# A change to a kernel

A Trainium2 kernel in raw Bass. Each change is traced through the code before it is run; then its result is given, and at the end why.

## The inputs

From the reference program:

~~~python
D_MODEL = 1024
BATCH = 1
SEQ = 512
DEPTH = 1
D_FF = 2816
D_PLE = 256
D_GMLP = D_MODEL
N_SGU_GROUPS = 4
CHUNK = 128
D_POOL = D_MODEL
POOL_WINDOWS = (2, 4, 8, 16)
N_POOL_GROUPS = len(POOL_WINDOWS)
D_IN = 2 * D_GMLP + D_POOL + 2 * D_MODEL
EPS = 1e-6
PLE_DIM = 256
D_MIX = D_MODEL
HEAD_DIM = 64
RMS_EPS = 1e-6
CONV_W = D_MIX // 4
CONV_K = 3
NSA_HEADS = 6
NSA_KV_HEADS = 2
NSA_GROUP = NSA_HEADS // NSA_KV_HEADS
NSA_W = NSA_HEADS * HEAD_DIM
NSA_KV_W = NSA_KV_HEADS * HEAD_DIM
CMP_BLOCK = 32
CMP_STRIDE = 16
SLC_BLOCK = 64
SLC_TOPK = 16
WIN = 512
Q_BLOCK = 128
FORCE_SCORE = 1e4
DIL_PAIRS = ((128, 1), (512, 4), (2048, 16))
DIL_HEADS_PER_PAIR = 2
DIL_HEADS = DIL_HEADS_PER_PAIR * len(DIL_PAIRS)
DIL_W = DIL_HEADS * HEAD_DIM
DIL_BLOCK = 128
IN_SIZES = ((CONV_W,) * 4
            + (NSA_W,) + (NSA_KV_W,) * 6
            + (NSA_HEADS * 3, NSA_W)
            + (DIL_W,) * 4)
D_IN_2 = sum(IN_SIZES)
_drawn_inputs = setup_inputs
def setup_inputs(seed=0):
    out = dict(first_inputs(seed))
    for name, value in second_inputs(seed + 1).items():
        if name != "x":
            out[name + "_2"] = value
    return out
def setup_inputs(seed=0):
    import zlib
    import numpy as np
    out = dict(_drawn_inputs(seed))
    spreads = {}
    factors = {'ffn1_pre_g': 4.346,
     'ffn1_post_g': 6.114,
     'mix_pre_g': 3.965,
     'sgu_norm_g': 23.774,
     'sgu_b': 8.0,
     'pool_scale': 6.094,
     'mix_post_g': 4.649,
     'ffn2_pre_g': 7.28,
     'ffn2_post_g': 8.0,
     'ple_pre_g': 8.0,
     'ple_post_g': 5.193,
     'norm_mix_2': 3.697,
     'conv_b_2': 34.098,
     'cmp_pe_2': 3.257,
     'p_2': 4.297,
     'w_ple_gate_2': 6.116,
     'w_ple_proj_2': 4.275}
    for name, (base, spread) in spreads.items():
        noise = np.random.default_rng([zlib.crc32(name.encode()), seed]).standard_normal(out[name].shape)
        drawn = base * np.exp(spread * noise) if base else spread * noise
        out[name] = __import__('jax').numpy.asarray(drawn.astype(out[name].dtype))
    for name, factor in factors.items():
        out[name] = (out[name] * factor).astype(out[name].dtype)
    return out
~~~

## The kernel

This version passes the check below. Parts that the changes do not touch are left out, as marked.

~~~python
from contextlib import ExitStack
import concourse.bass as bass
from concourse import mybir
F32 = mybir.dt.float32
F32R = mybir.dt.float32r
BF16 = mybir.dt.bfloat16
ALU = mybir.AluOpType
ACT = mybir.ActivationFunctionType
AX = mybir.AxisListType.X
T = 512
D = 1024
KD = D // 128
NEG = -1.0e30
EPS = 1e-6
SLOTS = 4
# ... lines 16 to 22 stand in the diff
    def event(self, key, by=1):
        self.n += by
        self.at[key] = self.n
        return self.sem, by
class Idle:
    def then_inc(self, sem, by):
        return self
class Engine:
    def __init__(self, e):
        self.e, self.met = e, {}
    def wait_ge(self, signal, key):
        if self.e and self.met.get(signal, 0) < signal.at[key]:
            self.met[signal] = signal.at[key]
            self.e.wait_ge(signal.sem, signal.at[key])
    def matmul(self, out, lhs, rhs, start, stop):
        return self.e.matmul(out, lhs, rhs, start=start, stop=stop) if self.e else Idle()
    def transpose(self, *a):
        return self.e.transpose(*a) if self.e else Idle()
    def activation(self, *a, **kw):
        return self.e.activation(*a, **kw) if self.e else Idle()
    def tensor_copy(self, *a):
        return self.e.tensor_copy(*a) if self.e else Idle()
    def tensor_tensor(self, *a):
        return self.e.tensor_tensor(*a) if self.e else Idle()
    def scalar_tensor_tensor(self, *a):
        return self.e.scalar_tensor_tensor(*a) if self.e else Idle()
    def tensor_scalar(self, *a):
        return self.e.tensor_scalar(*a) if self.e else Idle()
    def tensor_reduce(self, *a, **kw):
        return self.e.tensor_reduce(*a, **kw) if self.e else Idle()
    def reciprocal(self, *a):
        return self.e.reciprocal(*a) if self.e else Idle()
# ... lines 55 to 62 left out
    def dma_start(self, *a):
        return self.e.dma_start(*a) if self.e else Idle()
# ... lines 65 to 74 left out
def two_blocks(nc, A, out):
    ctx = ExitStack()
    with ctx:
        base, top = 16512, 229344
        place = {"at": base}
        def at(name, shape, dt, offset):
            return nc.alloc_sbuf_tensor_at(name, shape, dt, offset=offset)
        def sb(name, shape, dt):
            n = 1
            for s in shape[1:]:
                n *= s
            n *= 2 if dt == BF16 else 4
            o = place["at"]
            place["at"] = o + (n + 31) // 32 * 32
            assert place["at"] <= top, (name, place["at"] - top)
            return at(name, shape, dt, o), o
        h, _ = sb("h", [128, KD, T], F32)
        xh, _ = sb("xh", [128, KD, T], F32R)
        xl, _ = sb("xl", [128, KD, T], F32R)
        ah, ah_o = sb("ah", [128, KD, T], F32R)
        al, al_o = sb("al", [128, KD, T], F32R)
        bh, bh_o = sb("bh", [128, KD, T], F32R)
        bl, bl_o = sb("bl", [128, KD, T], F32R)
        f, f_o = sb("f", [128, KD, T], F32)
        raw, raw_o = sb("raw", [128, SLOTS, 1024], F32)
        wlo = at("wlo", [128, SLOTS, 1024], F32R, raw_o)
        whi, _ = sb("whi", [128, SLOTS, 1024], F32R)
        act_t, _ = sb("act_t", [128, 4, T], F32)
        tmp_t, _ = sb("tmp_t", [128, 4, T], F32)
        sq_t, _ = sb("sq_t", [128, 2, T], F32)
        rpre, _ = sb("rpre", [128, T], F32)
        rtok, _ = sb("rtok", [128, 4], F32)
        m_o = place["at"]
        place["at"] += 12 * 1024
        vnt, _ = sb("vnt", [128, 4, 256], F32)
# ... lines 110 to 116 stand in the diff
        md4, _ = sb("md4", [128, 2, 128], BF16)
        md16, _ = sb("md16", [128, 2, 128], BF16)
        mcmp, _ = sb("mcmp", [128, 4, 31], F32)
        eps, _ = sb("eps", [128, 1], F32)
        inv, _ = sb("inv", [128, 16], F32)
        gates, _ = sb("gates", [128, 4, 18], F32)
# ... lines 123 to 129 stand in the diff
        sgub = at("sgub", [128, 4, 128], F32, m_o + 10240)
        scr = at("scr", [128, 2, T], F32, bl_o)
        gate1 = at("gate1", [128, 4, T], F32, ah_o)
        sqf = at("sqf", [128, 2, 4, 2, 256], F32, f_o)
        acc = sqf[:, :, :, :, :].rearrange("p h b a c -> p h b (a c)")
# ... lines 135 to 156 left out
        w2s = at("w2s", [128, 2, 64], F32, bh_o + 26624 + 5408)
        dv = at("dv", [128, 4, 384], F32, ah_o)
        odil = at("odil", [128, 3, T], F32, m_o)
        nz = at("nz", [128, 3, T], F32, m_o + 6144)
        ptr = at("ptr", [128, 2, T], F32, f_o)
# ... lines 162 to 167 stand in the diff
        hs = [h[:, m, :] for m in range(KD)]
        fs = [f[:, m, :] for m in range(KD)]
        acts = [act_t[:, i, :] for i in range(4)]
        tmps = [tmp_t[:, i, :] for i in range(4)]
        sqs = [sq_t[:, i, :] for i in range(2)]
        every = []
        def signal(name):
            every.append(Signal(ctx.enter_context(nc.semaphore(name))))
            return every[-1]
        raw_in = [signal(f"raw_in{i}") for i in range(SLOTS)]
        x_in = [signal(f"x_in{i}") for i in range(4)]
        g_in, row_in = signal("g_in"), signal("row_in")
        ws_in, sgub_in, poolw_in, p_in = signal("ws_in"), signal("sgub_in"), signal("poolw_in"), signal("p_in")
        w1_in, w2_in, pe_in, out_done = signal("w1_in"), signal("w2_in"), signal("pe_in"), signal("out_done")
        unit_read, acc_done, turned = signal("unit_read"), signal("acc_done"), signal("turned")
        sum_done, spread_done, prep_mm = signal("sum_done"), signal("spread_done"), signal("prep_mm")
        f_turned = signal("f_turned")
        sgu_done, pooled_done = signal("sgu_done"), signal("pooled_done")
        score_done, p_turned, o_done = signal("score_done"), signal("p_turned"), signal("o_done")
        cmp_done = signal("cmp_done")
        w_hi, x_hi, squared, rooted = signal("w_hi"), signal("x_hi"), signal("squared"), signal("rooted")
        diag_act, activated, taken, exp_done = signal("diag_act"), signal("activated"), signal("taken"), signal("exp_done")
        pt_act, od_done, normed_act = signal("pt_act"), signal("od_done"), signal("normed_act")
        w_lo, x_lo, h_done, f_scaled = signal("w_lo"), signal("x_lo"), signal("h_done"), signal("f_scaled")
        r_done, diag_dve, rpre_done, mixed = signal("r_done"), signal("diag_dve"), signal("rpre_done"), signal("mixed")
        pt_dve, normed_dve = signal("pt_dve"), signal("normed_dve")
        scaled, h_summed = signal("scaled"), signal("h_summed")
        stored, nm_done, p_scaled = signal("stored"), signal("nm_done"), signal("p_scaled")
        const, gated_done, summed, pool_done = signal("const"), signal("gated_done"), signal("summed"), signal("pool_done")
        units = []
        plan = {}
        end_of = {}
# ... lines 200 to 206 left out
            def pieces(k0, n):
                o, got = 0, []
                for c0, c1 in parts:
                    src = w[row0 + k0 * 128:row0 + (k0 + n) * 128, c0:c1].rearrange("(k p) c -> p k c", p=128)
                    got.append((0, 128, 0, n, o, c1 - c0, src))
                    o += c1 - c0
                return got
# ... lines 214 to 223 left out
        def halves(name, w, nk, c0=0, cs=(0, 1)):
            for c in cs:
                add_units((name, c), plain(w, [(c0 + c * 512, c0 + c * 512 + 512)]), nk, 512, 3)
# ... lines 227 to 273 left out
        def wout_pieces(c0):
            def part(p0, p1, k, r0):
                return (p0, p1, k, 1, 0, 512, wout2[r0:r0 + p1 - p0, c0:c0 + 512].rearrange("p (k c) -> p k c", k=1))
            def pieces(k0, n):
                got = []
                for i, k in enumerate(out2_k[k0:k0 + n]):
                    if 2 <= k < 5:
                        got += [part(64 * g, 64 * g + 64, i, 256 + 192 * g + 64 * (k - 2)) for g in range(2)]
                    else:
                        got.append(part(0, 128, i, k * 128))
                return got
            return pieces
        for c in range(2):
# ... lines 287 to 295 stand in the diff
            r += n
        def col(name, m):
            return cols[:, colat[name] + m:colat[name] + m + 1]
        def tiles_of(hi, lo, key, n=KD, first=0):
            return [(hi[:, first + k, :], lo[:, first + k, :], (key, k)) for k in range(n)]
        XT = {s: tiles_of(xh, xl, s) for s in ("x0", "x1", "x2", "x3", "x4", "x5")}
        AT = {s: tiles_of(ah, al, s) for s in ("a", "y", "o")}
        BT = tiles_of(bh, bl, "b")
        PT = {s: tiles_of(bh, bl, s, 2, 4) for s in ("p", "p2")}
# ... lines 305 to 307 left out
        def along(group, tiles, ahead, background=None, pumps=(), hooks=None, leave=0):
            first, nk, _ = plan[group]
            for u in range(0, nk - 2 * leave, 2):
                ahead(first + u // 2)
                for ti in range(tiles):
                    if ti in pumps:
                        pump(background)
                    if hooks and (u, ti) in hooks:
                        hooks[u, ti]()
        pairs_dil = [(i, gi) for i in range(4) for gi in range(3)]
        pairs_sp = [(r_, i, b) for r_ in range(3) for i in range(4) for b in range(2)]
        DIL, PAIRS = 12, 36
# ... lines 320 to 332 left out
        def prob(n, j):
            if n < DIL:
                s = 2 * (n % 4) + j
                return (prb[:, s, :] if s < 4 else tmps[s - 4])[:, 0:blocks(n) * 128]
            return prb[:, 2 * (n % 2) + j, 0:blocks(n) * 128]
        def copied(n, j):
            return (pt_dve, (n, 1)) if j and n >= 6 else (pt_act, (n, 0))
        def t_bank(n, j):
# ... lines 341 to 347 stand in the diff
        def ft(i, c):
            return ftok[:, i, c * 512:(c + 1) * 512]
        def part(k, half):
            return hs[k][:, half * 256:(half + 1) * 256]
# ... lines 352 to 357 stand in the diff
            def ready(signal, key, half):
                pe.wait_ge(signal, (*key, half) if key[0] in HALVED else key)
            def gemm(group, x, tiles, by_token=False, order=None, pumps=(), hooks=None, ks=None, head=False, tail=False):
                first, nk, wid = plan[group]
# ... lines 362 to 367 left out
                for chunk in chunks:
                    halves_ = (0, 1) if len(chunk) == 2 and not by_token else (None,)
                    parts = [(m, half) for half in halves_ for m in order]
                    for pi, (m, half) in enumerate(parts):
                        for u in chunk:
                            n = first + u // 2
                            kn = min(2, nk - u)
# ... lines 375 to 381 stand in the diff
                                of = m // 2 if by_token else 1 if half is None else half
                                ready(x_hi, key, of)
                                for wi, xv in ((0, hi), (1, hi), (0, lo)):
                                    start = u + kk == 0 and wi == 0 and xv is hi and not half
# ... lines 386 to 390 left out
                                    else:
                                        c0, c1 = (0, T) if half is None else (256 * half, 256 * half + 256)
                                        t = pe.matmul(G[m][:, c0:c1], wv[wi][:, m * 128:(m + 1) * 128], xv[:, c0:c1], start, stop)
                                    if stop:
                                        t.then_inc(*acc_done.event((group, m)))
                                    elif xv is lo and kk == kn - 1 and pi == len(parts) - 1:
                                        t.then_inc(*unit_read.event(n))
# ... lines 398 to 425 left out
            def total(st, j, sq, first=False, end=False):
                if first and st in x0_after:
                    pe.wait_ge(rooted, x0_after[st])
                for i in range(4):
                    t = pe.matmul(X[0][:, i:i + 1], sq(i), ones[:, 0:1], first and i == 0, end and i == 3)
                t.then_inc(*sum_done.event((st, j)))
            def columns(tile):
                return lambda i: tile[:, i * 128:(i + 1) * 128]
            def spread(st):
                pe.wait_ge(r_done, st)
# ... lines 436 to 438 left out
            def pre_hooks(st):
                def sums():
                    pe.wait_ge(const, "ones")
                    if st == "s0":
                        pe.wait_ge(summed, (st, 7))
                        total(st, "acc", columns(acts[3]), True, True)
                    else:
                        pe.wait_ge(summed, (st, 0))
                        pe.wait_ge(h_summed, (st, 1))
                        total(st, "acc", lambda i: acc[:, i // 2, 0, (i % 2) * 128:(i % 2) * 128 + 128], True, True)
                def factor():
# ... lines 450 to 466 stand in the diff
                for g in range(4):
                    t = pe.transpose(X[2][:, g * 128:(g + 1) * 128], wsr[:, g, :], ident[:, :])
                t.then_inc(*prep_mm.event("ws"))
                yield
                yield
                yield
                for n, d in enumerate((4, 16)):
                    oh = scr[0:d, 1, n * 128:n * 128 + 128]
                    pe.wait_ge(const, ("onehot", n))
                    if n:
                        pe.wait_ge(scaled, ("md", 0))
                    pe.matmul(X[3][:, n * 128:n * 128 + 128], oh, oh, True, True).then_inc(*prep_mm.event(("onehot", n)))
                yield
            def ffn(name, x, post, hooks, pumps=(), head=False):
                for hf, (g0, g1) in enumerate(GROUPS):
                    for g in range(g0, g1):
                        gemm((name, "gu", g), x, 4, order=[0, 2, 1, 3], pumps=pumps if g else (),
                             hooks=hooks if g == 0 else None, head=head and g == 0)
# ... lines 485 to 788 left out
            for t_no, (name, m, n) in enumerate(tiles_in):
# ... lines 790 to 794 left out
                pe.wait_ge(w_lo, n)
                for k in range(KD):
                    hi, lo, _ = XT["x4"][k]
# ... lines 798 to 800 left out
                    if k == KD - 1:
                        t.then_inc(*acc_done.event(((name, m), 0)))
# ... lines 803 to 805 left out
            background.append(embed("p2", None))
            g_free[:] = [[(stored, tiles_in[-1 if m == len(tiles_in) % 2 - 1 or (m == 1 and len(tiles_in) % 2 == 0) else -2][0:2])]
                         for m in range(2)] + [[(pt_dve, (PAIRS - 1, 1))], [(mixed, ("ob", 1))]]
            for c in range(2):
# ... lines 810 to 839 stand in the diff
            def split_hi():
                n = split["n"]
                split["n"] += 1
                size = units[n][1] * units[n][2]
# ... lines 844 to 850 stand in the diff
            def operand(x, k, src):
                hi, _, key = x[k]
                act.activation(hi, src, ACT.Copy).then_inc(*x_hi.event(key))
            def square_f(st, c, i):
                n = 4 * c + i
                if n > 1:
                    act.wait_ge(squared, (st, (n - 2) // 4, (n - 2) % 4))
                act.activation(sqs[n % 2], ft(i, c), ACT.Square,
                               accum_out=(ss1 if c else ss0)[:, i:i + 1]).then_inc(*squared.event((st, c, i)))
            def norm_f(st, i, bias=None):
                act.wait_ge(squared, (st, 1, i))
                if bias is None:
                    act.wait_ge(scaled, (st, "bias"))
                act.activation(rpost[:, i:i + 1], ss1[:, i:i + 1], ACT.Sqrt, bias=bias0[:, i:i + 1] if bias is None else bias,
                               scale=1.0 / D).then_inc(*rooted.event((st, i)))
# ... lines 866 to 909 left out
            def start_hi(k):
                act.wait_ge(h_done, ("x0", k))
                act.wait_ge(scaled, "g")
                act.activation(xh[:, k, :], hs[k], ACT.Copy, scale=col("ffn1_pre_g", k)).then_inc(*x_hi.event(("x0", k)))
            def square(st, j, src, dst):
                act.activation(dst, src, ACT.Square).then_inc(*squared.event((st, j)))
            def pre_square(m):
                if m >= 3:
                    act.wait_ge(summed, ("s0", m - 2))
                square("s0", m, hs[m], sqs[m % 2] if m else acts[3])
            def root(st, key):
                act.wait_ge(sum_done, (st, key))
                act.activation(rtok[:, :], X[0][:, 0:4], ACT.Sqrt, bias=eps[:, 0:1], scale=1.0 / D).then_inc(*rooted.event(st))
            def sqrt_soon():
                act.wait_ge(const, "eps")
                act.activation(lnr[:, 0:1], eps[:, 0:1], ACT.Sqrt)
            def pre_hooks(st):
                def sums():
# ... lines 928 to 944 stand in the diff
                        if g or not first:
                            along((name, "gu", g), 4, ahead, background, pumps if g else (), hooks if g == 0 else None)
                        for p in range(2):
                            s = acts[2 * (g % 2) + p]
                            act.wait_ge(scaled, (name, g, p))
                            act.activation(s, s, ACT.Silu).then_inc(*activated.event((name, g, p)))
# ... lines 951 to 1199 left out
            for name, m, n in tiles_in:
# ... lines 1201 to 1215 left out
                if (name, m) == ("dz", 2):
                    for j in range(3):
                        act.wait_ge(stored, ("dz", j))
                        act.activation(acts[j], acts[j], ACT.Silu).then_inc(*activated.event(("dz", j)))
# ... lines 1220 to 1223 left out
            background.append(embed("p2"))
            for c in range(2):
                along(("out2", c), 4, ahead, background, (3,) if c else ())
                for m in range(4):
# ... lines 1228 to 1254 stand in the diff
            def split_lo():
                n = split["n"]
# ... lines 1257 to 1263 stand in the diff
                    split_lo()
            def operand(x, k, src):
                hi, lo, key = x[k]
                dve.wait_ge(x_hi, key)
                dve.tensor_tensor(lo, src, hi.bitcast(F32), ALU.subtract).then_inc(*x_lo.event(key))
            def operand_scaled(x, k, gain):
                hi, lo, key = x[k]
# ... lines 1271 to 1273 left out
            def turn(k):
                dve.wait_ge(turned, k)
                dve.tensor_copy(hs[k], X[k % 2][:, :]).then_inc(*h_done.event(("x0", k)))
            def inverse(st, src=None):
                dve.wait_ge(rooted, st)
                r = lnr if st == "ln" else rtok
                dve.reciprocal(r[:, :], r[:, :]).then_inc(*r_done.event(st))
            def pre_hooks(st):
                def sums():
                    inverse(st)
# ... lines 1284 to 1298 left out
                    dve.tensor_scalar(bias0, ss0, 1.0 / D, EPS, ALU.mult, ALU.add).then_inc(*scaled.event((st, "bias")))
# ... lines 1300 to 1371 left out
                    dve.wait_ge(spread_done, pre)
                    dve.tensor_copy(rpre[:, :], X[1][:, :]).then_inc(*rpre_done.event(pre))
            def prepare():
                yield
# ... lines 1376 to 1382 stand in the diff
                                      ALU.mult).then_inc(*scaled.event(("half", n)))
                yield
                dve.wait_ge(prep_mm, "ws")
                dve.tensor_copy(wst[:, :, :].rearrange("p g s -> p (g s)"), X[2][:, :]).then_inc(*scaled.event("ws"))
# ... lines 1387 to 1389 left out
                for n in range(2):
                    dve.wait_ge(prep_mm, ("onehot", n))
                    dve.tensor_scalar(scr[:, 0, 128 + n * 128:256 + n * 128], X[3][:, n * 128:n * 128 + 128], -1.0, -NEG,
                                      ALU.add, ALU.mult).then_inc(*scaled.event(("md", n)))
                yield
            def ffn(name, st, post, pre, gains, head, hooks, pumps=(), first=0):
                def evict(c, i):
                    dve.wait_ge(acc_done, ((name, "dn", 1, c), i))
# ... lines 1398 to 1761 left out
                    dve.tensor_scalar(cv, u, w[2], col("conv_b_2", m), ALU.mult, ALU.add).then_inc(*mixed.event(("conv", m, 1)))
# ... lines 1763 to 1781 left out
            for c in range(2):
                along(("out2", c), 4, ahead, background, (3,) if c else ())
                for m in range(4):
                    j = 4 * c + m
                    dve.wait_ge(acc_done, (("out2", c), m))
# ... lines 1787 to 1811 stand in the diff
                pass
            def gather(st, j, acc):
                pool.wait_ge(squared, (st, j))
                if j > 1:
                    pool.wait_ge(summed, (st, j - 1))
                pool.tensor_tensor(acc, acc, sqs[j % 2], ALU.add).then_inc(*summed.event((st, j)))
            def gather_first(st, key):
                for b in range(1, 4):
                    pool.wait_ge(squared, (key, b, 0))
                    if b > 1:
                        pool.wait_ge(summed, (st, 0, b - 1))
                    pool.tensor_tensor(acc[:, 0, 0, :], acc[:, 0, 0, :], acc[:, 0, b, :],
                                       ALU.add).then_inc(*summed.event((st, 0, b)))
# ... lines 1825 to 1833 stand in the diff
                pieces(wsr[:, :, :], A["sgu_w"][0].rearrange("g t s -> t g s"), ws_in, "ws")
                pieces(sgub[:, :, :].rearrange("p g t -> p (g t)"),
                       A["sgu_b"].rearrange("a g t -> a (g t)").partition_broadcast(128), sgub_in, "sgub")
                pieces(poolw[:, :, :, :], A["pool_w"][0].rearrange("g (k p) d -> p g k d", p=128), poolw_in, "poolw")
                pool.wait_ge(ws_in, "ws")
# ... lines 1839 to 1942 left out
            pool.wait_ge(sum_done, ("s4", "acc"))
# ... lines 1944 to 1947 left out
            for j in range(2):
                pool.wait_ge(activated, ("z", j))
                pool.wait_ge(pool_done, ("conv", j))
                pool.tensor_tensor(tmps[j], acts[1 + 2 * j], ccv[:, j, :], ALU.mult).then_inc(*gated_done.event(("z", j)))
            for j in range(3):
                pool.wait_ge(activated, ("dz", j))
                if j < 2:
                    pool.wait_ge(x_lo, ("o", j))
                pool.tensor_tensor(tmps[(0, 1, 3)[j]], acts[j], odil[:, j, :], ALU.mult).then_inc(*gated_done.event(("dz", j)))
# ... lines 1957 to 1963 stand in the diff
                s = j % SLOTS
                if j >= SLOTS:
                    sp.wait_ge(*read_of(j - SLOTS))
                v = raw[:, s, 0:nk * wid].rearrange("p (k c) -> p k c", k=nk)
                for p0, p1, k0, n, o, c, src in got:
                    sp.dma_start(v[p0:p1, k0:k0 + n, o:o + c], src).then_inc(*raw_in[s].event(j, 16))
            sp.dma_start(rows[0:8, :], A["ffn1_pre_g"][0].rearrange("(a c) -> a c", c=128)).then_inc(*g_in.event("g", 16))
            for n in range(4):
                sp.dma_start(xrow[:, :, n * 256:(n + 1) * 256],
                             A["x"][0].rearrange("(i p) c -> p i c", p=128)[:, :, n * 256:(n + 1) * 256]).then_inc(*x_in[n].event("x", 16))
                if n < 3:
                    send(n)
            sp.wait_ge(prep_mm, "g")
            for j in range(3, len(units)):
                send(j)
# ... lines 1979 to 1992 stand in the diff
            program(Engine(None))
        for s in every:
            s.n = 0
        block = ctx.enter_context(nc.Block())
        @block.sync
        def _(e):
            sync(Engine(e))
        @block.gpsimd
        def _(e):
            gpsimd(Engine(e))
        @block.vector
        def _(e):
            vector(Engine(e))
        @block.scalar
        def _(e):
# ... lines 2008 to 2035 left out
~~~

## The check

Each version is built for the chip and then run in the instruction-level simulator with its race detector on. The run must end, and the outputs must be finite and agree with the reference within bounds. A version can fail by a data race, a semaphore race, a deadlock, NaN or inf, wrong values, a read of memory that it has not written, or a refusal by the build. The simulator fills memory that was never written with NaN and refuses most reads of bytes that still belong to an earlier tile. The race detector takes semaphore waits and drains, with what follows from them, as order. Queue order serves between TensorE's matmuls and transposes, except in the row-tile case below; on another engine it does not order a compute instruction's write after an earlier compute instruction's read, whatever the distance. It also counts as data races, when nothing orders them, two engines on one PSUM bank and 32-partition quadrant, reads included; two matmuls from different row tiles of one tiling mode into one bank and quadrant; and two Pool instructions in which different Q7 cores both read or both write the same 16 partitions, the cores being counted from each operand's start partition. A wait on an engine's compute instruction covers its earlier compute instructions. Most reads of SBUF or PSUM bytes last written under another tensor's name are refused, padding included.

## Change 1, to the kernel above

~~~diff
--- before.py
+++ after.py
@@ -16,7 +16,7 @@
 AHEAD = 2
 COLS = [("ffn1_pre_g", 8), ("ffn1_post_g", 8), ("mix_pre_g", 8), ("sgu_norm_g", 8), ("pool_scale", 8),
         ("mix_post_g", 8), ("ffn2_pre_g", 8), ("ffn2_post_g", 8), ("ple_pre_g", 8), ("ple_post_g", 8),
-        ("norm_mix_2", 8), ("norm_final_2", 8), ("conv_w_2", 6), ("conv_b_2", 2)]
+        ("norm_mix_2", 8), ("conv_w_2", 6), ("conv_b_2", 2)]
 class Signal:
     def __init__(self, sem):
         self.sem, self.at, self.n = sem, {}, 0
@@ -110,7 +110,7 @@
         ident, _ = sb("ident", [128, 128], F32)
         identb, _ = sb("identb", [128, 128], BF16)
         ones, _ = sb("ones", [128, 128], F32)
-        cols, _ = sb("cols", [128, 104], F32)
+        cols, _ = sb("cols", [128, 96], F32)
         half, _ = sb("half", [128, 16], F32)
         mcaus, _ = sb("mcaus", [128, 128], BF16)
         mband, _ = sb("mband", [128, 2, 128], BF16)
@@ -123,7 +123,7 @@
         mv, _ = sb("mv", [128, 4, 2], F32)
         bnst, _ = sb("bnst", [128, 4, 2, 6], F32)
         lnr, _ = sb("lnr", [128, 4], F32)
-        rows, _ = sb("rows", [104, 128], F32)
+        rows, _ = sb("rows", [96, 128], F32)
         post, _ = sb("post", [128, 16], F32)
         poolw = at("poolw", [128, 4, 2, 256], F32, m_o)
         wst = at("wst", [128, 4, 128], F32, m_o + 8192)
@@ -162,6 +162,9 @@
         prb = at("prb", [128, 4, T], F32, f_o + 4096)
         stat = at("stat", [128, 256], F32, f_o + 14336)
         w1s = at("w1s", [128, 2, 32, 64], F32, al_o)
+        lhi = at("lhi", [128, 1024], F32R, ah_o)
+        llo = at("llo", [128, 1024], F32R, al_o)
+        grow = at("grow", [128, 1024], F32, bh_o)
         perow = at("perow", [32, 2, 2, 64], F32, ah_o + 8192)
         G = [ctx.enter_context(nc.psum_tensor(f"G{i}", [128, T], F32)) for i in range(4)]
         X = [ctx.enter_context(nc.psum_tensor(f"X{i}", [128, T], F32)) for i in range(4)]
@@ -287,9 +290,13 @@
             add_units(("out2", c), wout_pieces(c * 512), KD, 512, 3)
         for c in range(2):
             halves("pg2", A["w_ple_gate_2"][0], KD, 0, (c,))
-            halves("pp2", A["w_ple_proj_2"][0], 2, 0, (c,))
+            if c == 0:
+                halves("pp2", A["w_ple_proj_2"][0], 2)
+        LAST = plan["pp2", 1][0]
         def read_of(n):
-            return (acc_done, end_of[n]) if n in end_of else (unit_read, n)
+            return (w_lo, n) if n == LAST else (acc_done, end_of[n]) if n in end_of else (unit_read, n)
+        def parts_of(n):
+            return (lhi, llo) if n == LAST else (whi[:, n % SLOTS, :], wlo[:, n % SLOTS, :])
         colat, r = {}, 0
         for name, n in COLS:
             colat[name] = r
@@ -341,7 +348,7 @@
             if n < 6:
                 return X[2][:, 256 * j:256 * j + blocks(n) * 128]
             return (G[2] if j else X[2])[:, 0:blocks(n) * 128]
-        x0_after = {"s1": "s0", "s2": "s1", "s3": "s2", "s4": "s3", "fin": "s4"}
+        x0_after = {"s1": "s0", "s2": "s1", "s3": "s2", "s4": "s3"}
         BOUNDARY = {"p1": "x1", "p2": "x2", "p3": "x3", "p4": "x4"}
         HALVED = set(BOUNDARY.values())
         POST_OF = {x: st for st, x in BOUNDARY.items()}
@@ -352,6 +359,8 @@
         def turned_f(k):
             return X[k // 2][:, (k % 2) * 256:(k % 2) * 256 + 256]
         ss0, ss1, bias0, rpost = (post[:, 4 * n:4 * n + 4] for n in range(4))
+        def kept(i, c):
+            return (stored if i % 2 else taken, ("h", i, c))
         def tensor(pe):
             background = []
             g_free = [[] for _ in range(4)]
@@ -375,7 +384,7 @@
                             pe.wait_ge(w_lo, n)
                             for kk in range(kn):
                                 hi, lo, key = x[ks[u + kk] if ks else u + kk]
-                                wv = [w[:, n % SLOTS, kk * wid:(kk + 1) * wid] for w in (whi, wlo)]
+                                wv = [w[:, kk * wid:(kk + 1) * wid] for w in parts_of(n)]
                                 if u + kk == 0:
                                     for s, v in g_free[m]:
                                         pe.wait_ge(s, v)
@@ -450,17 +459,13 @@
                     spread(st)
                 at = (6, 0) if st == "s0" else (6, 1)
                 return {at: sums, (6, 2): factor} if st != "s3" else {at: sums}
-            def post_sums(st):
-                for j in range(4, KD):
-                    pe.wait_ge(squared, (st, j))
-                    total(st, j, columns(sqs[j % 2] if j < 6 else acts[j - 5]), False, j == KD - 1)
             def prepare():
                 yield
                 yield
                 yield
                 pe.wait_ge(row_in, "rows")
                 pe.wait_ge(const, "ident")
-                pe.transpose(X[2][:, 0:104], rows[:, :], ident[0:104, 0:104]).then_inc(*prep_mm.event("cols"))
+                pe.transpose(X[2][:, 0:96], rows[:, :], ident[0:96, 0:96]).then_inc(*prep_mm.event("cols"))
                 yield
                 pe.wait_ge(const, "ws")
                 pe.wait_ge(scaled, "cols")
@@ -810,30 +815,58 @@
                 gemm(("out2", c), AT["o"], 4, pumps=(3,) if c else (), ks=out2_k)
                 g_free[:] = [[(h_done, ("x5", 4 * c + m))] for m in range(4)]
             drain(background)
-            gemm(("pg2", 0), XT["x5"], 4, pumps=(1, 3))
-            g_free[:] = [[(activated, ("pg2", m))] for m in range(4)]
-            gemm(("pp2", 0), PT["p2"], 4, pumps=(3,))
-            g_free[:] = [[(mixed, ("pg2", m))] for m in range(4)]
-            def sums():
-                pe.wait_ge(summed, ("fin", 3))
-                pe.wait_ge(exp_done, (PAIRS - 1, 1))
-                total("fin", "acc", columns(acts[0]), True)
-            gemm(("pg2", 1), XT["x5"], 4, pumps=(1, 3), hooks={(6, 0): sums})
-            g_free[:] = [[(activated, ("pg2", 4 + m))] for m in range(4)]
-            gemm(("pp2", 1), PT["p2"], 4, pumps=(3,))
-            post_sums("fin")
-            banks = [(X[1], None), (X[2], None), (X[3], None)] + [(G[i], (mixed, ("pg2", 4 + i))) for i in range(4)]
-            for n in range(8):
-                hf, i = n // 4, n % 4
-                bank, free = banks[n % 7]
-                if n == 7:
-                    pe.wait_ge(activated, ("out", 0))
-                elif free:
-                    pe.wait_ge(*free)
+            def to_token(i, c):
+                if c:
+                    pe.wait_ge(*kept(i, 0))
+                elif i < 2:
+                    pe.wait_ge(exp_done, (PAIRS - 1, 1))
+                elif i == 2:
+                    pe.wait_ge(pt_act, (PAIRS - 1, 0))
+                else:
+                    pe.wait_ge(scaled, ("p2", 1))
                 for j in range(4):
-                    pe.wait_ge(f_scaled, ("out", 4 * hf + j))
-                    t = pe.transpose(bank[:, j * 128:(j + 1) * 128], fs[4 * hf + j][:, i * 128:(i + 1) * 128], ident[:, :])
-                t.then_inc(*turned.event(("out", n)))
+                    pe.wait_ge(h_done, ("x5", 4 * c + j))
+                    t = pe.transpose(X[i][:, j * 128:(j + 1) * 128], hs[4 * c + j][:, i * 128:(i + 1) * 128], ident[:, :])
+                t.then_inc(*turned.event(("h", i, c)))
+            gemm(("pg2", 0), XT["x5"], 4, by_token=True,
+                 hooks={(2 + 4 * c, i): lambda i=i, c=c: to_token(i, c) for c in range(2) for i in range(4)})
+            g_free[:] = [[(activated, ("pg2", 0, i))] for i in range(4)]
+            gemm(("pp2", 0), PT["p2"], 4, by_token=True)
+            def gates(blocks_):
+                first = plan["pg2", 1][0]
+                for u in range(4):
+                    n = first + u
+                    pe.wait_ge(w_lo, n)
+                    for i in blocks_:
+                        if u == 0:
+                            pe.wait_ge(mixed, ("pg2", 0, i))
+                        for kk in range(2):
+                            hi, lo, _ = XT["x5"][2 * u + kk]
+                            wv = [w[:, kk * 512:(kk + 1) * 512] for w in parts_of(n)]
+                            for wi, xv in ((0, hi), (1, hi), (0, lo)):
+                                t = pe.matmul(G[i][:, :], xv[:, i * 128:(i + 1) * 128], wv[wi],
+                                              u == 0 and kk == 0 and wi == 0 and xv is hi, u == 3 and kk == 1 and xv is lo)
+                        if u == 3:
+                            t.then_inc(*acc_done.event((("pg2", 1), i)))
+            def embedded(i, bank, c0, c1, key):
+                pe.wait_ge(w_lo, LAST)
+                pe.wait_ge(*kept(i, 1))
+                for kk in range(2):
+                    hi, lo, _ = PT["p2"][kk]
+                    wv = [w[:, kk * 512 + c0:kk * 512 + c1] for w in parts_of(LAST)]
+                    for wi, xv in ((0, hi), (1, hi), (0, lo)):
+                        t = pe.matmul(bank[:, c0:c1], xv[:, i * 128:(i + 1) * 128], wv[wi],
+                                      kk == 0 and wi == 0 and xv is hi, kk == 1 and xv is lo)
+                t.then_inc(*acc_done.event((("pp2", 1), key)))
+            gates((0, 1))
+            embedded(0, X[0], 0, 512, 0)
+            embedded(1, X[1], 0, 512, 1)
+            gates((2,))
+            embedded(2, X[2], 0, 512, 2)
+            gates((3,))
+            embedded(3, X[3], 0, 256, 3)
+            pe.wait_ge(mixed, ("pg2", 1, 0))
+            embedded(3, X[0], 256, 512, 4)
         def scalar(act):
             background = []
             split = {"n": 0, "reach": 0}
@@ -844,7 +877,9 @@
                 act.wait_ge(raw_in[n % SLOTS], n)
                 if n >= SLOTS:
                     act.wait_ge(*read_of(n - SLOTS))
-                act.activation(whi[:, n % SLOTS, 0:size], raw[:, n % SLOTS, 0:size], ACT.Copy).then_inc(*w_hi.event(n))
+                if n == LAST:
+                    act.wait_ge(acc_done, (("out2", 1), 3))
+                act.activation(parts_of(n)[0][:, 0:size], raw[:, n % SLOTS, 0:size], ACT.Copy).then_inc(*w_hi.event(n))
             def ahead(n):
                 while split["n"] <= min(n + split["reach"], len(units) - 1):
                     split_hi()
@@ -928,17 +963,6 @@
                     act.wait_ge(const, "eps")
                     root(st, "acc")
                 return {(6, 0): sums}
-            def post_square(st, j, src, done):
-                act.wait_ge(*done)
-                if j == 3:
-                    act.wait_ge(summed, (st, 1))
-                if j in (4, 5):
-                    act.wait_ge(summed, (st, j - 2))
-                if j == 0:
-                    dst = acts[0]
-                else:
-                    dst = sqs[j % 2] if j < 6 else acts[j - 5]
-                square(st, j, src, dst)
             def ffn(name, post, pre, gain, head, hooks, pumps=(), first=0):
                 for hf, (g0, g1) in enumerate(GROUPS):
                     for g in range(g0, g1):
@@ -1228,27 +1252,63 @@
                     act.wait_ge(h_done, ("x5", 4 * c + m))
                     operand(XT["x5"], 4 * c + m, hs[4 * c + m])
             drain(background)
-            for c in range(2):
-                along(("pg2", c), 4, ahead, background, (1, 3))
-                for m in range(4):
-                    act.wait_ge(acc_done, (("pg2", c), m))
-                    if c and m == 0:
-                        act.wait_ge(sum_done, ("fin", "acc"))
-                    elif c:
-                        act.wait_ge(mixed, ("pg2", m))
-                    act.activation(acts[m], G[m][:, :], ACT.Sigmoid).then_inc(*activated.event(("pg2", 4 * c + m)))
-                along(("pp2", c), 4, ahead, background, (3,))
+            def keep_h(i, c):
+                act.wait_ge(turned, ("h", i, c))
+                act.activation(ft(i, c), X[i][:, :], ACT.Copy).then_inc(*taken.event(("h", i, c)))
+            def gate_2(c, i):
+                act.wait_ge(acc_done, (("pg2", c), i))
                 if c:
-                    sqrt_soon()
-                for m in range(4):
-                    post_square("fin", 4 * c + m, hs[4 * c + m], (h_done, ("out", 4 * c + m)))
-            root("fin", 7)
-            for n in range(0, 8, 2):
-                i = n % 4
-                act.wait_ge(turned, ("out", n))
-                act.wait_ge(r_done, "fin")
-                act.activation(acts[n // 2], ((X[1], X[2], X[3]) + tuple(G))[n % 7][:, :], ACT.Copy,
-                               scale=rtok[:, i:i + 1]).then_inc(*activated.event(("out", n)))
+                    act.wait_ge(mixed, ("pg2", 0, i))
+                act.activation(acts[i], G[i][:, :], ACT.Sigmoid).then_inc(*activated.event(("pg2", c, i)))
+            def square_out(c, i):
+                act.wait_ge(h_done, ("out", c, i))
+                square_f("fin", c, i)
+            def root_out(i):
+                act.wait_ge(scaled, ("fin", "bias3" if i == 3 else "bias"))
+                act.wait_ge(squared, ("fin", 1, i))
+                act.activation(rpost[:, i:i + 1], ss1[:, i:i + 1], ACT.Sqrt, bias=bias0[:, i:i + 1],
+                               scale=1.0 / D).then_inc(*rooted.event(("fin", i)))
+            def norm_out(i):
+                act.wait_ge(r_done, ("fin", i))
+                act.wait_ge(scaled, ("out", i))
+                act.activation(ft(i, 0), ft(i, 0), ACT.Copy, scale=rpost[:, i:i + 1]).then_inc(*activated.event(("out", i)))
+            along(("pg2", 0), 4, ahead, None, (),
+                  {(2 + 4 * c, i): lambda i=i, c=c: keep_h(i, c) for c in range(2) for i in (0, 2)})
+            for i in range(4):
+                gate_2(0, i)
+            along(("pp2", 0), 4, ahead)
+            square_out(0, 0)
+            square_out(0, 1)
+            ahead(LAST)
+            square_out(0, 2)
+            square_out(0, 3)
+            ahead(len(units) - 1)
+            gate_2(1, 0)
+            gate_2(1, 1)
+            sqrt_soon()
+            square_out(1, 0)
+            root_out(0)
+            square_out(1, 1)
+            root_out(1)
+            norm_out(0)
+            norm_out(1)
+            gate_2(1, 2)
+            sqrt_soon()
+            square_out(1, 2)
+            root_out(2)
+            act.activation(lnr[:, 1:2], eps[:, 0:1], ACT.Sigmoid)
+            norm_out(2)
+            gate_2(1, 3)
+            sqrt_soon()
+            act.wait_ge(h_done, ("out", 1, 3))
+            act.wait_ge(squared, ("fin", 1, 2))
+            act.activation(sqs[1][:, 0:256], ft(3, 1)[:, 0:256], ACT.Square,
+                           accum_out=lnr[:, 2:3]).then_inc(*squared.event(("fin", 1, "3a")))
+            act.wait_ge(h_done, ("out", 1, 4))
+            act.activation(sqs[1][:, 256:512], ft(3, 1)[:, 256:512], ACT.Square,
+                           accum_out=ss1[:, 3:4]).then_inc(*squared.event(("fin", 1, 3)))
+            root_out(3)
+            norm_out(3)
         def vector(dve):
             background = []
             split = {"n": 0, "reach": 0}
@@ -1257,7 +1317,8 @@
                 split["n"] += 1
                 size = units[n][1] * units[n][2]
                 dve.wait_ge(w_hi, n)
-                dve.tensor_tensor(wlo[:, n % SLOTS, 0:size], raw[:, n % SLOTS, 0:size], whi[:, n % SLOTS, 0:size].bitcast(F32),
+                hi, lo = parts_of(n)
+                dve.tensor_tensor(lo[:, 0:size], raw[:, n % SLOTS, 0:size], hi[:, 0:size].bitcast(F32),
                                   ALU.subtract).then_inc(*w_lo.event(n))
             def ahead(n):
                 while split["n"] <= min(n + split["reach"], len(units) - 1):
@@ -1376,7 +1437,7 @@
                 yield
                 yield
                 dve.wait_ge(prep_mm, "cols")
-                dve.tensor_copy(cols[:, :], X[2][:, 0:104]).then_inc(*scaled.event("cols"))
+                dve.tensor_copy(cols[:, :], X[2][:, 0:96]).then_inc(*scaled.event("cols"))
                 dve.wait_ge(scaled, "cols")
                 for n, w in enumerate(("ffn1_post_g", "ffn2_post_g")):
                     dve.tensor_scalar(half[:, 8 * n:8 * n + 8], cols[:, colat[w]:colat[w] + 8], 0.5, None,
@@ -1787,25 +1848,57 @@
                     dve.tensor_tensor(hs[j], G[m][:, :], hs[j], ALU.add).then_inc(*h_done.event(("x5", j)))
                     operand(XT["x5"], j, hs[j])
             drain(background)
-            for c in range(2):
-                along(("pg2", c), 4, ahead, background, (1, 3))
-                along(("pp2", c), 4, ahead, background, (3,))
-                for m in range(4):
-                    j = 4 * c + m
-                    dve.wait_ge(activated, ("pg2", j))
-                    dve.wait_ge(acc_done, (("pp2", c), m))
-                    dve.tensor_tensor(tmps[m], G[m][:, :], acts[m], ALU.mult).then_inc(*mixed.event(("pg2", j)))
-                    dve.wait_ge(mixed, ("pg2", j))
-                    dve.tensor_tensor(hs[j], hs[j], tmps[m], ALU.add).then_inc(*h_done.event(("out", j)))
-                    dve.wait_ge(h_done, ("out", j))
-                    dve.tensor_scalar(fs[j], hs[j], col("norm_final_2", j), None, ALU.mult).then_inc(*f_scaled.event(("out", j)))
-            inverse("fin")
-            for n in range(1, 8, 2):
-                i = n % 4
-                dve.wait_ge(turned, ("out", n))
-                dve.wait_ge(r_done, "fin")
-                dve.tensor_scalar(tmps[n // 2], ((X[1], X[2], X[3]) + tuple(G))[n % 7][:, :], rtok[:, i:i + 1], None,
-                                  ALU.mult).then_inc(*mixed.event(("out", n)))
+            def keep_h(i, c):
+                dve.wait_ge(turned, ("h", i, c))
+                dve.tensor_copy(ft(i, c), X[i][:, :]).then_inc(*stored.event(("h", i, c)))
+            def mix(c, i, bank, c0=0, c1=512, key=None):
+                key = i if key is None else key
+                dve.wait_ge(activated, ("pg2", c, i))
+                dve.wait_ge(acc_done, (("pp2", c), key))
+                if c:
+                    dve.wait_ge(h_done, ("out", 0, i))
+                dve.tensor_tensor(tmps[i][:, c0:c1], bank[:, c0:c1], acts[i][:, c0:c1],
+                                  ALU.mult).then_inc(*mixed.event(("pg2", c, key)))
+                dve.wait_ge(mixed, ("pg2", c, key))
+                dve.wait_ge(*kept(i, c))
+                dve.tensor_tensor(ft(i, c)[:, c0:c1], ft(i, c)[:, c0:c1], tmps[i][:, c0:c1],
+                                  ALU.add).then_inc(*h_done.event(("out", c, key)))
+            def gain_out(i):
+                dve.wait_ge(squared, ("fin", 0, i))
+                dve.wait_ge(p_in, "gain")
+                dve.tensor_tensor(ft(i, 0), ft(i, 0), grow[:, 0:512], ALU.mult).then_inc(*scaled.event(("out", i)))
+            def norm_out(i):
+                dve.wait_ge(rooted, ("fin", i))
+                dve.reciprocal(rpost[:, i:i + 1], rpost[:, i:i + 1]).then_inc(*r_done.event(("fin", i)))
+                dve.wait_ge(r_done, ("fin", i))
+                dve.scalar_tensor_tensor(ft(i, 1), ft(i, 1), rpost[:, i:i + 1], grow[:, 512:1024], ALU.mult,
+                                         ALU.mult).then_inc(*mixed.event(("out", i)))
+            along(("pg2", 0), 4, ahead, None, (),
+                  {(2 + 4 * c, i): lambda i=i, c=c: keep_h(i, c) for c in range(2) for i in (1, 3)})
+            along(("pp2", 0), 4, ahead)
+            mix(0, 0, G[0])
+            mix(0, 1, G[1])
+            ahead(LAST)
+            mix(0, 2, G[2])
+            mix(0, 3, G[3])
+            ahead(len(units) - 1)
+            dve.wait_ge(squared, ("fin", 0, 3))
+            dve.tensor_scalar(bias0, ss0, 1.0 / D, EPS, ALU.mult, ALU.add).then_inc(*scaled.event(("fin", "bias")))
+            for i in range(4):
+                gain_out(i)
+            mix(1, 0, X[0])
+            mix(1, 1, X[1])
+            norm_out(0)
+            norm_out(1)
+            mix(1, 2, X[2])
+            norm_out(2)
+            mix(1, 3, X[3], 0, 256, 3)
+            mix(1, 3, X[0], 256, 512, 4)
+            dve.wait_ge(squared, ("fin", 1, "3a"))
+            dve.wait_ge(scaled, ("fin", "bias"))
+            dve.scalar_tensor_tensor(bias0[:, 3:4], lnr[:, 2:3], 1.0 / D, bias0[:, 3:4], ALU.mult,
+                                     ALU.add).then_inc(*scaled.event(("fin", "bias3")))
+            norm_out(3)
         def gpsimd(pool):
             background = []
             def ahead(n):
@@ -1825,9 +1918,6 @@
                 pool.wait_ge(summed, (st, 0, 3))
                 pool.tensor_tensor(acc[:, 0, 0, 0:256], acc[:, 0, 0, 0:256], acc[:, 0, 0, 256:512],
                                    ALU.add).then_inc(*summed.event((st, 0)))
-            def post_gather(st):
-                for j in range(1, 4):
-                    gather(st, j, acts[0])
             def pieces(dst, src, sig, key):
                 pool.dma_start(dst, src).then_inc(*sig.event(key, 16))
             def prepare():
@@ -1957,7 +2047,7 @@
             for k in (0, 1, 2, 3, 4, 5, 6, 7):
                 pool.wait_ge(x_lo, ("o", k))
             pieces(prow[:, :, :], A["p_2"][0, 0].rearrange("(i p) c -> p i c", p=128), p_in, "p2")
-            post_gather("fin")
+            pieces(grow[:, :], A["norm_final_2"].rearrange("(a c) -> a c", a=1).partition_broadcast(128), p_in, "gain")
         def sync(sp):
             def send(j):
                 got, nk, wid = units[j]
@@ -1979,14 +2069,13 @@
                 if j == 8:
                     for name, n in COLS:
                         src = A[name][0].rearrange("k (a c) -> (k a) c", c=128) if name == "conv_w_2" else \
-                            (A[name] if name == "norm_final_2" else A[name][0]).rearrange("(a c) -> a c", c=128)
+                            A[name][0].rearrange("(a c) -> a c", c=128)
                         sp.dma_start(rows[colat[name]:colat[name] + n, :], src).then_inc(*row_in.event("rows", 16))
             orow = out[0].rearrange("(i p) c -> p i c", p=128)
-            for n in range(8):
-                hf, i = n // 4, n % 4
-                sp.wait_ge(mixed if n % 2 else activated, ("out", n))
-                sp.dma_start(orow[:, i, hf * 512:hf * 512 + 512],
-                             (tmps if n % 2 else acts)[n // 2]).then_inc(*out_done.event("out", 16))
+            for i in range(4):
+                for c in ((1, 0) if i == 3 else (0, 1)):
+                    sp.wait_ge(mixed if c else activated, ("out", i))
+                    sp.dma_start(orow[:, i, c * 512:c * 512 + 512], ft(i, c)).then_inc(*out_done.event("out", 16))
             sp.wait_ge(out_done, "out")
         programs = (sync, gpsimd, vector, scalar, tensor)
         for program in programs:
~~~

### Trace

1. Hunks in order.
- COLS loses `norm_final_2`; `cols` and `rows` go from 104 to 96.
- New overlays: `lhi` on `ah_o`, `llo` on `al_o`, `grow` on `bh_o`, 4096 bytes per partition each.
- Units are reordered: both `pp2` halves come before `pg2` 1. `LAST` and `parts_of` are new, and `read_of` gains a case for `LAST`.
- `x0_after` loses "fin"; `kept` is added; gemm takes weights from `parts_of`; `post_sums` is removed.
- The PE tail is now token-major: `to_token` into X[0..3], `gates` into G[i], `embedded` into X.
- ACT and DVE tails use `ft`, `ss0`, `ss1`, `bias0`, `rpost`, `lnr`.
- Pool adds a DMA of `grow` on `p_in`; sync stores from `ft`.

2. Columns. Eleven entries of 8 give 88, plus 6 and 2 makes 96. This matches `rows[96,128]`, `ident[0:96, 0:96]` and `X[2][:, 0:96]`. SBUF shrinks by 32 bytes in `cols` and adds only overlays.

3. Unit order, with LAST = L: `pg2` 0 is L-5..L-2, `pp2` 0 is L-1, `pp2` 1 is L, `pg2` 1 is L+1..L+4. Does any slot lack its reader signal? `gates` posts no `unit_read`, but only L+5 and later would need L+1 onward, and the list ends at L+4. Unit L+3 needs `read_of(L-1)`, which should be the `acc_done` of the by-token group. L+4 needs `read_of(L)`, which is `(w_lo, n) if n == LAST`. L leaves `whi` untouched and DVE has read `raw` by then, so the slot is free. `split_hi(L)` already waited on L-4, the previous holder of the slot in `whi` and `wlo`.

4. `lhi` and `llo` cover tiles 0 and 1 of "o". Could PE still be reading them? `act.wait_ge(acc_done, (("out2", 1), 3))` stands before the ACT write, and DVE follows `w_hi`. PE reads under the names `lhi` and `llo` after `w_lo`. Size is 2*512 = 1024, the full width. Closed.

5. PSUM. `to_token(i, 0)` writes X[i] after the exp, pt_act or p2 waits. `to_token(i, 1)` waits `kept(i, 0)`, and `embedded` waits `kept(i, 1)`. `embedded(3, X[0], 256, 512, 4)` waits `mixed, ("pg2", 1, 0)`, the multiply that reads all of X[0]. G[i] is overwritten after `mixed, ("pg2", 0, i)`. Each engine pair on a bank is ordered.

6. Deadlock. At u=2, PE's hooks need only `h_done`; ACT copies i=0,2 and DVE copies i=1,3 at the same hooks. At u=6 PE needs `kept(i, 0)`, already issued. ACT calls `ahead(LAST)` after two squares, and DVE calls it after two mixes, so `w_hi` and `w_lo` pair up. Later, ACT `norm_out(0)` waits `r_done` from DVE, which has passed `mix(1, 1)`. `gate_2(1, 3)` follows ACT `norm_out(2)`, which needs DVE `norm_out(2)`, placed before `mix(1, 3)`. No cycle appears. The use of hooks inside gemm lies in left-out lines.

7. Norm arithmetic for block 3. `lnr[:, 2:3]` gets the first half sum; DVE forms `bias0[:, 3:4]` as lnr/D plus the earlier ss0/D + EPS; `root_out(3)` adds ss1/D and waits "bias3". The `sqs[1]` rewrite waits `squared, ("fin", 1, 2)`, which covers n=5, the previous writer. Values agree with a root-mean-square over 1024 columns.

8. In-place `ft`. `gain_out` waits `squared, ("fin", 0, i)`, so the ACT read is done. ACT `norm_out` waits `scaled, ("out", i)`. DVE `norm_out` waits `rooted`, which follows the squares of `ft(i, 1)`. Stores wait `mixed` or `activated` under the right key. `mix(1, i)` waits `h_done, ("out", 0, i)` before rewriting `tmps[i]`, and `gate_2(1, i)` waits `mixed` before rewriting `acts[i]`. Closed.

9. Name `gates`: `def gates(blocks_)` makes it local in all of `tensor`. A use of the SBUF tensor `gates` earlier in that function would fail, but none is printed, so nothing rests on it.

10. `grow`. Pool waits all `x_lo, ("o", k)`, then issues `pieces(prow[:, :, :], ..., p_in, "p2")` and directly `pieces(grow[:, :], ..., p_in, "gain")`. Its bytes are tiles 0 and 1 of `bh`; p2 uses tiles 4 and 5. The overlays in the left-out lines cannot be checked.

11. Does the shared `p_in` hold? `event` adds 16 per transfer. If the first block's "p" is one transfer, the targets are p = 16, p2 = 32, gain = 48. Before the change "p2" was the last transfer on this semaphore, so its target needed every increment. Now "gain" is issued with no wait after "p2", and both are in flight. A wait for "p2" asks for a count that the gain increments can partly or wholly supply. The Trainium skill's page on DMA says completion is not FIFO per issuing engine, and that two transfers in flight on one semaphore can pass an intermediate wait early; it calls for one semaphore per transfer in flight.

12. Is there a waiter at the intermediate value? The p2 embedding consumes `prow`, reaching `scaled, ("p2", 1)` and PT["p2"]. Its wait on `p_in` is in left-out lines, yet `p_in` is the only signal that this load raises, so the consumer likely waits there at key "p2". Could something hold "gain" back until that wait is met? The two `pieces` calls are adjacent, and `pieces` is only a `dma_start` with `then_inc`. Nothing orders them.

13. Are other shared semaphores alike? `row_in` and `out_done` collect many transfers, but the row reader waits on the total, since `at["rows"]` ends at the last. `raw_in[s]` reuse is separated by `read_of`, and `x_in` has one semaphore per chunk. Only `p_in` has an intermediate target with a later increment in flight.

14. Weighing. PSUM, slots, in-place updates and wait order close. The remaining fault is the "p2" wait on `p_in`, which gain's increments can meet. It is structural on every schedule, so the race detector should report it before any value can be wrong. The doubt is that the waiter is unprinted and that the detector might take one queue's transfers as ordered. The forecast is a semaphore race.

Verdict before the run: it fails with a semaphore race (chance of passing: 33 in 100).

### Result

The version failed with a semaphore race.

~~~text
SemaphoreRace: PE (I-13436) waits for semaphore $113 p_in >= 32, which can be met by Pool (I-1174) (incremented it to 32) and also by Pool (I-1175) (incremented it to 48): on hardware the wait may pass after either.
~~~

## Trying a fix

Steps 11 and 12 found this. PE waits for `p_in` >= 32, the "p2" count; Pool I-1174 is "p2" reaching 32 and I-1175 is "gain" reaching 48, issued with no order between them. The `grow` load needs its own semaphore, for which DVE then waits.

~~~diff
--- before.py
+++ after.py
@@ -180,5 +180,5 @@
         raw_in = [signal(f"raw_in{i}") for i in range(SLOTS)]
         x_in = [signal(f"x_in{i}") for i in range(4)]
-        g_in, row_in = signal("g_in"), signal("row_in")
+        g_in, row_in, gain_in = signal("g_in"), signal("row_in"), signal("gain_in")
         ws_in, sgub_in, poolw_in, p_in = signal("ws_in"), signal("sgub_in"), signal("poolw_in"), signal("p_in")
         w1_in, w2_in, pe_in, out_done = signal("w1_in"), signal("w2_in"), signal("pe_in"), signal("out_done")
@@ -1866,5 +1866,5 @@
             def gain_out(i):
                 dve.wait_ge(squared, ("fin", 0, i))
-                dve.wait_ge(p_in, "gain")
+                dve.wait_ge(gain_in, "gain")
                 dve.tensor_tensor(ft(i, 0), ft(i, 0), grow[:, 0:512], ALU.mult).then_inc(*scaled.event(("out", i)))
             def norm_out(i):
@@ -2048,5 +2048,5 @@
                 pool.wait_ge(x_lo, ("o", k))
             pieces(prow[:, :, :], A["p_2"][0, 0].rearrange("(i p) c -> p i c", p=128), p_in, "p2")
-            pieces(grow[:, :], A["norm_final_2"].rearrange("(a c) -> a c", a=1).partition_broadcast(128), p_in, "gain")
+            pieces(grow[:, :], A["norm_final_2"].rearrange("(a c) -> a c", a=1).partition_broadcast(128), gain_in, "gain")
         def sync(sp):
             def send(j):
~~~

"p2" is again the last increment of `p_in`, so 32 can be met only by its full set, and `gain_in` has one transfer and one target, 16. DVE still waits before it reads `grow`. The list of signals grows by one, which should fit in the 256 semaphores on the core, of which some are reserved. The remaining risk is a hidden fault in the new tail or in the bytes under `grow`, whose earlier users are partly left out; the printed waits look complete. Chance of passing: 82 in 100.

The patched version passed the check.

The run confirms that no wait on `p_in` can now be met by the "gain" increments, and that the rest passes this check; it was not run on a chip. The patch cures the fault, adds no order and keeps both loads in flight, at the price of one more semaphore. `pool.wait_ge(p_in, "p2")` between the two loads would also order them, but would give up that overlap, so "needs its own semaphore" is too strong.

## Why change 1 failed

The deciding rule is in the Trainium skill's DMA page: a load's 16 increments come from up to 16 DMA engines that finish independently, so while two loads are in flight on one semaphore, a count below their joint total does not show that the first has landed. On a chip PE could likewise read a partly loaded `prow` (not run).

The trace in hindsight. The forecast was right, and steps 10 to 12 decided it. Step 11 took the single transfer for "p" as an assumption and step 12 inferred the waiter from left-out lines; the message settles both. It also settles step 14's doubt whether the detector takes one queue's transfers as ordered: for these two it does not. Step 6 left the hooks inside gemm unseen and step 10 the overlays under `grow`; the patched version keeps both, which clears them under this check only. Step 6 is wrong that PE's hooks at u=2 need only `h_done`: `to_token(i, 0)` also waits `exp_done`, `pt_act` or `scaled`, as step 5 itself lists; the patched version keeps these waits, so the forecast does not change.

To carry over. When a DMA is added on a semaphore that already has waiters, check whether any wait targets a count below the new total while the new transfer can be in flight; if so, give the new transfer its own semaphore, as the DMA page asks, or issue it only after the earlier count has been waited for, or let that wait ask for the new total.
